# A change to a kernel

A Trainium2 kernel in Tile. Each change is traced through the code before it is run; then its result is given, and at the end why.

## The inputs

From the reference program:

~~~python
D_MODEL = 1024
BATCH = 1
SEQ = 256
DEPTH = 2
N_MIXERS = 4
HEADS_PER_GROUP = 4
GROUP_WIDTH = D_MODEL // N_MIXERS
HD = GROUP_WIDTH // HEADS_PER_GROUP
MIX_WIDTH = N_MIXERS * GROUP_WIDTH
NSA_HEADS = HEADS_PER_GROUP
NSA_CMP_LEN = 32
NSA_CMP_STRIDE = 16
NSA_CMP_HIDDEN = 4 * HD
NSA_SEL_LEN = 64
NSA_TOPK = 16
NSA_WINDOW = 512
DIFF_HEADS = HEADS_PER_GROUP
DIFF_QK_DIM = HD // 2
DIFF_V_DIM = HD
GLA_HEADS = HEADS_PER_GROUP
GLA_DK = HD // 2
GLA_DV = HD
GLA_GATE_RANK = 16
GLA_TAU = 16.0
HG_HEADS = HEADS_PER_GROUP
HG_DK = HD
HG_DV = HD
CHUNK = 64
Q_BLOCK = 128
D_FF = 7 * D_MODEL // 2
N_EXPERTS = 8
TOP_K = 2
D_FF_EXPERT = 7 * D_MODEL // 2
PLE_DIM = 256
EPS = 1e-6
NEG = -1e30
BIG = 1e30
IN_COLS = sum(IN_SPLITS)
kernel_name = 'hybrid_nsa_diff_gla_hgrn2_moe_block'
~~~

The reference program's inputs, by name, type and shape:

~~~text
x: float32 [1, 256, 1024]
p: float32 [2, 1, 256, 256]
norm_attn: float32 [2, 1024]
w_in: float32 [2, 1024, 3228]
w_out: float32 [2, 1024, 1024]
nsa_cmp_pos: float32 [2, 2, 32, 64]
nsa_cmp_w1: float32 [2, 2, 2048, 256]
nsa_cmp_w2: float32 [2, 2, 256, 64]
nsa_qk_gain: float32 [2, 4, 64]
diff_qk_gain: float32 [2, 2, 32]
diff_lambda: float32 [2, 4, 32]
diff_norm: float32 [2, 64]
gla_w_gate2: float32 [2, 16, 128]
gla_b_gate: float32 [2, 128]
gla_norm: float32 [2, 64]
hgrn_lb_logits: float32 [2, 256]
hgrn_norm: float32 [2, 64]
norm_ffn: float32 [2, 1024]
ffn_w_gate: float32 [1, 1024, 3584]
ffn_w_up: float32 [1, 1024, 3584]
ffn_w_down: float32 [1, 3584, 1024]
moe_router: float32 [1, 1024, 8]
moe_w_gate: float32 [1, 8, 1024, 3584]
moe_w_up: float32 [1, 8, 1024, 3584]
moe_w_down: float32 [1, 8, 3584, 1024]
ple_norm: float32 [2, 1024]
ple_w_gate: float32 [2, 1024, 1024]
ple_w_proj: float32 [2, 256, 1024]
~~~

## The kernel

This version passes the check below. Parts that the changes do not touch are left out, as marked.

~~~python
import math
from bisect import bisect
from contextlib import ExitStack, contextmanager
import numpy as np
import concourse.bass as bass
import concourse.tile as tile
from concourse import mybir
from concourse._compat import with_exitstack
F32 = mybir.dt.float32
F32R = mybir.dt.float32r
BF16 = mybir.dt.bfloat16
U8 = mybir.dt.uint8
I32 = mybir.dt.int32
U32 = mybir.dt.uint32
AF = mybir.ActivationFunctionType
ALU = mybir.AluOpType
AX = mybir.AxisListType
P = 128
D = 1024
NK = D // P
DEPTH = 2
EPS = 1e-6
NEG = -1e30
N_EXP = 8
NB = 7
RAW = 2048
PAR = {}
_o = 0
for _n, _w in (("lam", 128), ("dn", 64), ("gn", 64), ("rn", 64), ("lb", 512), ("cg", 6), ("pos", 32),
               ("w2", 256), ("wg2", 128), ("router", 64)):
    PAR[_n] = slice(_o, _o + _w)
    _o += _w
NPAR = _o
CF = {}
_o = 0
for _n, _w in (("ident", 128), ("esel", 3 * 10), ("rsel", 3 * 128), ("sel", 64), ("dup", 256), ("hm2", 2),
               ("hm4", 4), ("hm2m", 2), ("hm4m", 4), ("hm4s", 4), ("valid", 2), ("iota", 128), ("iota8", 8)):
    CF[_n] = slice(_o, _o + _w)
    _o += _w
NCF = _o
CB = {}
_o = 0
for _n, _w in (("ident", 128), ("causal", 128), ("cmp", 64), ("tri", 128), ("ones", 128), ("bd", 256)):
    CB[_n] = slice(_o, _o + _w)
    _o += _w
NCB = _o
QS = (((0, 1, 2, 3),), ((0, 1), (2, 3)))
W = (50.0, 58.0, 34.0, 18.0)
LEVELS = (256, 128, 64, 32, 16, 8, 4, 2)
@with_exitstack
def decoder_trunk(ctx: ExitStack, tc: tile.TileContext, A, out, stop=None, tap=None):
    nc = tc.nc
    sb = ctx.enter_context(tc.tile_pool(name="sb", bufs=1))
    ps = ctx.enter_context(tc.tile_pool(name="ps", bufs=1, space=bass.MemoryType.PSUM))
    dr = ctx.enter_context(tc.tile_pool(name="dr", bufs=1, space=bass.MemoryType.DRAM))
    BUFS = {"raw": 3, "hi": 2, "lo": 2, "x": 2, "g": 1, "par": 1, "sm": 24, "sm2": 4, "d": 2, "c": 4, "e": 2}
    MIXER = {"A2": (4, 2048), "S1": (4, 1024), "A1": (2, 1024), "k2": (3, 2048), "ll": (2, 3168), "q": (5, 4096),
             "k1": (3, 1024), "S8": (4, 8192), "at": (6, 1024), "F1": (1, 1024), "Vt": (1, 7168), "mix": (1, 8192)}
    FFN = ({"S1": (14, 1024), "hi+": (2, 8192), "lo+": (2, 8192), "raw+": (5, 8192), "S8": (2, 8192),
            "S2": (4, 2048)},
           {"hi+": (1, 8192), "lo+": (1, 8192), "S8": (2, 8192), "raw+": (8, 8192), "S1": (4, 1024),
            "S2": (6, 2048)})
    count = [0]
    turn = {}
    phase = {}
    @contextmanager
    def phase_pool(name, bufs):
        with tc.tile_pool(name=name, bufs=1, reuse_waits="tile") as pool:
            for tag, (n, size) in bufs.items():
                count[0] += 1
                pool.tile([P, size // 4], F32, name=f"{tag}_{count[0]}", tag=tag, bufs=n)
            phase.update(pool=pool, bufs={tag: n for tag, (n, _) in bufs.items()})
            turn.update(hi=-1, lo=-1)
            yield
            phase.clear()
    def T(tag, shape, dt=F32, keep=False):
        count[0] += 1
        name = f"{tag}_{count[0]}"
        if phase and tag + "+" in phase["bufs"] and not keep:
            n = BUFS[tag] + phase["bufs"][tag + "+"]
            turn[tag] = (turn.get(tag, -1) + 1) % n
            if turn[tag] >= BUFS[tag]:
                return phase["pool"].tile(shape, dt, name=name, tag=tag + "+", bufs=n - BUFS[tag])
        if tag in BUFS:
            return sb.tile(shape, dt, name=name, tag=tag, bufs=BUFS[tag])
        return phase["pool"].tile(shape, dt, name=name, tag=tag, bufs=phase["bufs"][tag])
    def PS(tag, shape, dt=F32):
        count[0] += 1
        return ps.tile(shape, dt, name=f"p{tag}_{count[0]}", tag="p" + tag, bufs=BUFS[tag])
    V, S, G, PE = nc.vector, nc.scalar, nc.gpsimd, nc.tensor
    def f(ap):
        return ap.bitcast(F32)
    def act_copy(o, i, scale=1.0):
        return S.activation(o, i, AF.Copy, scale=scale)
    plan = []
    def plan_layer(i):
# ... lines 97 to 102 left out
        plan.extend(A["w_out"][i, t] for t in range(4))
        ends.append(len(plan))
        plan.extend((A["p"][i], A["ple_proj"][i]))
        if i == 0:
# ... lines 107 to 110 left out
        else:
            gu = [(e, b) for e in range(N_EXP) for b in range(NB)]
            for n, (e, b) in enumerate(gu):
                plan.extend(A["moe_gu"][e, b, t] for t in range(4))
                if n:
                    e1, b1 = gu[n - 1]
                    plan.extend(A["moe_dn"][e1, 2 * b1 + t] for t in range(2))
            plan.extend(A["moe_dn"][N_EXP - 1, 2 * (NB - 1) + t] for t in range(2))
        plan.extend(A["ple_gate"][i, t] for t in range(4))
        ends.append(len(plan))
    ends = []
    for i in range(DEPTH):
        plan_layer(i)
    ring = []
    at = [0, 0]
    def load_next():
        if at[0] < len(plan):
            src = plan[at[0]]
            n = src.shape[1]
            t = T("raw", [P, RAW], keep=bisect(ends, at[0]) != bisect(ends, at[1]))
            nc.sync.dma_start(t[:, :n], src)
            ring.append(t[:, :n])
            at[0] += 1
    def pop():
        while at[0] < min(at[1] + BUFS["raw"] + phase["bufs"].get("raw+", 0) - 1, len(plan)) or at[0] <= at[1]:
            load_next()
        at[1] += 1
        return ring.pop(0)
    last = {}
    def split(x, o_hi, o_lo, note=True):
        a = act_copy(o_hi, x)
        b = V.tensor_tensor(o_lo, x, f(o_hi), op=ALU.subtract)
        if note:
            last.update(act=a, dve=b)
        return a, b
    ready = []
    fence = {}
    def ahead(n, parts=2):
        ready.extend([pop_split(parts) for _ in range(n)])
    def hold():
        fence.update(last)
    def after(ins, eng):
        if eng in fence:
            tc.add_manual_dep(ins.ins, fence[eng].ins.name,
                              mybir.DependencyInfo(mybir.DependencyClass.NoSync, mybir.DependencyReason.DATA),
                              reason="order")
    def pop_split(parts=2):
        if ready:
            return ready.pop(0)
        r = pop()
        n = r.shape[1]
        hi, lo = T("hi", [P, RAW], F32R)[:, :n], T("lo", [P, RAW], F32R)[:, :n]
        for c in range(0, n, n // parts):
            cs = slice(c, c + n // parts)
            a, b = split(r[:, cs], hi[:, cs], lo[:, cs], False)
            after(a, "act")
            after(b, "dve")
        return hi, lo
    def mm3(o, lh, ll, rh, rl, start, stop):
        PE.matmul(o, lh, rh, start=start, stop=False)
        PE.matmul(o, lh, rl, start=False, stop=False)
        PE.matmul(o, ll, rh, start=False, stop=stop)
    def mm(o, l, r, start=True, stop=True):
        PE.matmul(o, l, r, start=start, stop=stop, skip_group_check=True)
    h = sb.tile([P, 2, D], F32, name="h")
    cf = sb.tile([P, NCF], F32, name="cf")
    nc.sync.dma_start(h[:, 0, :], A["x"][0])
    nc.sync.dma_start(cf[:, :P], A["const_f"][:, :P])
    one = sb.tile([P, 1], F32, name="one")
    V.memset(one, 1.0)
    ident = cf[:, CF["ident"]]
    def transpose(o, i):
        PE.transpose(o, i, ident[:i.shape[0], :i.shape[0]])
    mhalf = sb.tile([P, 8], F32, name="mhalf")
    V.memset(mhalf, -0.5)
    def rstd(ss, n, w):
        r = T("sm", [P, w])
        V.tensor_scalar(r[:n], ss[:n], EPS, None, op0=ALU.add)
        G.tensor_tensor(r[:n], r[:n], mhalf[:n, :w], op=ALU.pow)
        return r
    def gain_row(name, i):
        g = T("g", [P, D])
        src = A[name]
        nc.scalar.dma_start(g, bass.AP(tensor=src.tensor, offset=src.offset + i * D, ap=[[0, P], [1, D]]))
        return g
    def norm(g, cn, x, t):
        ss = T("sm", [P, 2])
        for q in range(2):
            cols = slice(q * 512, (q + 1) * 512)
            S.activation(cn[:, t, cols], h[:, t, cols], AF.Square, scale=1.0 / 32.0, accum_out=ss[:, q:q + 1])
        rs = T("sm", [P, 1])
        V.scalar_tensor_tensor(rs, ss[:, 0:1], EPS, ss[:, 1:2], op0=ALU.add, op1=ALU.add)
        G.tensor_tensor(rs, rs, mhalf[:, :1], op=ALU.pow)
        for q in range(2):
            cols = slice(q * 512, (q + 1) * 512)
            V.scalar_tensor_tensor(cn[:, t, cols], h[:, t, cols], rs, g[:, cols], op0=ALU.mult, op1=ALU.mult)
            transposed(cn, t, q, *x)
    def two():
        return T("x", [P, NK, 256], F32R), T("x", [P, NK, 256], F32R)
    def transposed(x, t, q, xh, xl):
        pt = PS("e", [P, 4, P])
        for c in range(4):
            transpose(pt[:, c, :], x[:, t, (4 * q + c) * P:(4 * q + c + 1) * P])
        split(pt, xh[:, 4 * q:4 * q + 4, t * P:(t + 1) * P], xl[:, 4 * q:4 * q + 4, t * P:(t + 1) * P])
    g_next = gain_row("norm_attn", 0)
    nc.sync.dma_start(h[:, 1, :], A["x"][1])
    cb = sb.tile([P, NCB], BF16, name="cb")
    msk = sb.tile([P, 7, 64], U8, name="msk")
    tcat = sb.tile([P, 9 * P], F32R, name="tcat")
    identb = cb[:, CB["ident"]]
    def late_consts():
        nc.scalar.dma_start(cf[:, P:], A["const_f"][:, P:])
        nc.scalar.dma_start(cb, A["const_b"])
        tf = T("S8", [P, 9 * P + 7 * 64])
        nc.scalar.dma_start(tf, A["const_t"])
        V.tensor_copy(tcat, tf[:, :9 * P])
        V.tensor_copy(msk.rearrange("p a b -> p (a b)"), tf[:, 9 * P:])
    def product_part(acc, q, xh, xl, w=None, ts=(0, 1)):
        wh, wl = [v.rearrange("p (k n) -> p k n", k=2) for v in w or pop_split()]
        for t in ts:
            for kk in range(2):
                for n in range(2):
                    k = 2 * q + kk
                    mm3(acc[t][n], xh[:, k, t * P:(t + 1) * P], xl[:, k, t * P:(t + 1) * P],
                        wh[:, kk, n * 512:(n + 1) * 512], wl[:, kk, n * 512:(n + 1) * 512],
                        k == 0, k == NK - 1)
                yield 1.3
    def now(stream):
        while True:
            try:
                next(stream)
            except StopIteration as e:
                return e.value
    def weave(*streams):
        left = {n: [g, 0.0, total] for n, (g, total) in enumerate(streams)}
        values = [None] * len(streams)
        while left:
            for n in sorted(left, key=lambda n: left[n][1] / left[n][2]):
                try:
                    w = next(left[n][0])
                except StopIteration as e:
                    values[n] = e.value
                    del left[n]
                    break
                if w:
                    left[n][1] += w
                    break
            else:
                raise RuntimeError("the streams wait for each other")
        return values
    def mixers(i, g_attn):
        lam_init = 0.8 - 0.6 * math.exp(-0.3 * i)
        par = T("par", [P, NPAR])
        if i == 0:
            load_next()
            load_next()
        nc.scalar.dma_start(par, A["params"][i])
        if i == 0:
            late_consts()
        cg = par[:, PAR["cg"]]
        cn = T("S8", [P, 2, D])
        xh, xl = two()
        ahead(2)
        for t in range(2):
            norm(g_attn, cn, (xh, xl), t)
        Vt = T("Vt", [P, 2, 896])
        mix = T("mix", [P, 2, D])
        v_slc, v_win, d_v, g_v, r_i = 0, 64, 128, 384, 640
        dup = cf[:, CF["dup"]]
        def t_group():
            acc = [PS("d", [P, 424]) for _ in range(2)]
            for q in range(2):
                yield from t_part(acc, q, (0, 1))
            return acc
        def t_part(acc, q, ts, w=None):
            wh, wl = [v.rearrange("p (k n) -> p k n", k=4) for v in w or pop_split()]
            for kk in range(4):
                for t in ts:
                    k = 4 * q + kk
                    mm3(acc[t], xh[:, k, t * P:(t + 1) * P], xl[:, k, t * P:(t + 1) * P],
                        wh[:, kk, :], wl[:, kk, :], k == 0, k == NK - 1)
                yield 0.55 * len(ts)
        def c_pair():
            wh, wl = pop_split()
            wh = wh.rearrange("p (k n) -> p k n", k=NK)
            wl = wl.rearrange("p (k n) -> p k n", k=NK)
            o = PS("d", [P, 2, 256])
            for c in range(2):
                for k in range(NK):
                    mm3(o[:, c, :], wh[:, k, c * P:(c + 1) * P], wl[:, k, c * P:(c + 1) * P],
                        xh[:, k, :], xl[:, k, :], k == 0, k == NK - 1)
                    if k % 4 == 3:
                        yield 1.3
            return o
        gz = T("S8", [P, 2, 2, 396])
        z, ls = gz[:, 0], gz[:, 1]
        gl = T("sm2", [P, 2, 16])
        acc = [PS("d", [P, 424]) for _ in range(2)]
        w = [pop_split() for _ in range(2)]
        for t in range(2):
            for q in range(2):
                now(t_part(acc, q, (t,), w[q]))
            V.tensor_copy(gl[:, t, :], acc[t][:, 268:284])
            act_copy(z[:, t, :268], acc[t][:, :268])
# ... lines 315 to 321 left out
        pst = PS("c", [P, 2, 10])
        o = now(c_pair())
        sq = T("S1", [P, 256])
        S.activation(sq, o[:, 0, :], AF.Square)
# ... lines 326 to 329 left out
        act_copy(kv, o[:, 1, :])
        o = now(c_pair())
        sq = T("A2", [P, 2, 256])
        S.activation(sq, o, AF.Square)
# ... lines 334 to 363 left out
        def spread(dst, src, m, n):
            V.tensor_tensor(dst, src.unsqueeze(1).to_broadcast([P, n, 256]),
                            m.unsqueeze(2).to_broadcast([P, n, 256]), op=ALU.mult)
# ... lines 367 to 381 left out
        qn = T("q", [P, 4, 256])
        rn = now(queries(2, mgn, cf[:, CF["hm2m"]], 64.0 ** -0.5, [qn, qn]))
        pd = PS("e", [P, 2, 256])
        for j in range(2):
# ... lines 386 to 396 left out
        for j in range(2):
            for l in range(16):
                if l % 8 == 0:
                    w1 = pop().rearrange("p (l n) -> p l n", n=256)
                gq = 2 * j + l % 2
                PE.matmul(ph[32 * gq:32 * gq + 32, :], Xc[:, j, l, :], w1[:, l % 8, :],
                          start=l < 2, stop=l >= 14, skip_group_check=True)
        hs = T("S1", [P, 256])
        V.tensor_copy(hs, ph)
# ... lines 406 to 410 left out
        S.activation(sg, pht, AF.Exp, scale=-1.0)
# ... lines 412 to 434 left out
        S.activation(kcT, pkc, AF.Copy, scale=cg[:, 2:3])
# ... lines 436 to 446 left out
        S.activation(ls, ls, AF.Exp, scale=-1.0)
        S.activation(ls, ls, AF.Ln, bias=one)
# ... lines 449 to 453 left out
        if i > 0:
# ... lines 455 to 462 left out
            S.activation(ls[:, :, :256], zf, AF.Ln)
        lh, ll = T("ll", [P, 2, 396], F32R), T("ll", [P, 2, 396], F32R)
        split(ls, lh, ll)
        pk = PS("c", [P, 2, 256])
        for c in range(2):
# ... lines 468 to 471 left out
        def finish(m, t, po):
            osl = mix[:, t, m * 256:(m + 1) * 256].rearrange("p (h d) -> p h d", d=64)
            s2 = T("F1", [P, 4, 64])
            S.activation(s2, po, AF.Square, scale=0.125)
            ss = T("sm", [P, 4])
            V.tensor_reduce(ss, s2, axis=AX.X, op=ALU.add)
            rs = rstd(ss, P, 4)
            if m == 1:
                V.tensor_tensor(osl, po, ngain.unsqueeze(1).to_broadcast([P, 4, 64]), op=ALU.mult)
            else:
                V.tensor_tensor(osl, po, osl, op=ALU.mult)
            V.tensor_tensor(osl, osl, rs.unsqueeze(2).to_broadcast([P, 4, 64]), op=ALU.mult)
        ngain = T("sm2", [P, 64])
        S.mul(ngain, par[:, PAR["dn"]], 1.0 - lam_init)
        def scores(qs, heads, t, ka):
            o = PS("c", [P, len(heads), (t + 1) * P])
            for a, hd in enumerate(heads):
                mm(o[:, a, :], qs[:, hd, t * P:(t + 1) * P], ka[:, :(t + 1) * P], True, False)
                mm(o[:, a, t * P:], identb, cb[:, CB["causal"]], False, True)
            return o
        def softmax(o, sc):
            n = o.shape[1]
            mx = T("sm", [P, 4])[:, :n]
            V.tensor_reduce(mx, o, axis=AX.X, op=ALU.max)
            V.scalar_tensor_tensor(mx, mx, -1.0, sc, op0=ALU.mult, op1=ALU.mult)
            p = T("A2", [P, n, o.shape[2]])
            sm = T("sm", [P, 4])[:, :n]
            for a in range(n):
# ... lines 500 to 504 left out
        def turned(t, p, on_act):
            n = p.shape[1]
            pt = PS("c", [P, n, t + 1, P])
            for a in range(n):
                for kb in range(t + 1):
                    transpose(pt[:, a, kb, :], p[:, a, kb * P:(kb + 1) * P])
            s = T("A2", [P, n, t + 1, P])
            if on_act:
                act_copy(s, pt)
            else:
                V.tensor_copy(s, pt)
            return s
        def weighted(po, s, vof):
            for a in range(s.shape[1]):
                for kb in range(s.shape[2]):
                    mm(po[:, a, :], s[:, a, kb, :], vof(a, kb), kb == 0, kb == s.shape[2] - 1)
        def nsa_cmp(t):
            osl = mix[:, t, 0:256].rearrange("p (h d) -> p h d", d=64)
            pc = PS("c", [P, 4, 32])
            for a in range(4):
                mm(pc[:, a, :], qn[:, a, t * P:(t + 1) * P], kcT, True, False)
                mm(pc[:, a, :], identb, cb[:, CB["cmp"]][:, t * 32:(t + 1) * 32], False, True)
            p, r = softmax(pc, rn[:, t, :])
            V.tensor_tensor(r, r, nsg[:, t, :, 0], op=ALU.mult)
# ... lines 529 to 559 left out
        def differential(t, c, hs):
# ... lines 561 to 563 left out
            W = T("A1", [P, n, (t + 1) * P])
# ... lines 565 to 588 left out
        def halves(ap, B):
            return ap.rearrange("p (b s r) -> p b s r", s=2, r=B // 2)
        def decays(c):
            src = slice(268, 396) if c == 0 else slice((c - 1) * P, c * P)
            E = T("S8", [P, 8, 256])
            sc = 1.0 / 16.0 if c == 0 else 1.0
            for t in range(2):
                for n in range(2):
                    o = PS("e", [P, 4, P])
                    r = tcat[:, (t + 4 * n) * P:(t + 4 * n + 4) * P]
                    mm(o, lh[:, t, src], r, True, False)
                    mm(o, ll[:, t, src], r, False, True)
                    if t == 0:
                        S.activation(E[:, 4 * n:4 * n + 4, :P], o, AF.Exp, scale=sc)
# ... lines 603 to 607 left out
                    yield 0.5
            kk = kg[:, 0, :] if c == 0 else kr[:, c - 1, :]
            for n, B in enumerate(LEVELS):
                lo = halves(E[:, n, :], B)[:, :, 0, :]
                G.tensor_tensor(lo, lo, halves(kk, B)[:, :, 0, :], op=ALU.mult)
            return E
        def head_pair(E, q, d):
            Z = T("S8", [P, 2, 8, P])
            for n, B in enumerate(LEVELS):
                r = B // 2
                up = halves(E[:, n, :], B)[:, :, 1, :].unsqueeze(1).to_broadcast([P, 2, 256 // B, r])
# ... lines 619 to 622 left out
            for t in range(2):
                V.tensor_tensor(at_[t], ident.unsqueeze(1).to_broadcast([P, 2, P]),
                                d[:, t, :].unsqueeze(2).to_broadcast([P, 2, P]), op=ALU.mult)
                for ns in ((7, 6, 5, 4), (3, 2, 1)):
                    pl = PS("e", [P, len(ns), 2, 64])
                    for j, n in enumerate(ns):
                        mm(pl[:, j, :, :], E[:, n, t * P:(t + 1) * P], Z[:, :, n, t * 64:(t + 1) * 64])
                    for j, n in enumerate(ns):
                        B = LEVELS[n]
# ... lines 632 to 641 left out
        def linear_out(m, at4, vcol, ts=(0, 1)):
            for t in ts:
                po = PS("e", [P, 4, 64])
                for a in range(4):
                    at_ = at4[a // 2]
                    vs = slice(vcol + a * 64, vcol + a * 64 + 64)
                    if t:
                        mm(po[:, a, :], at_[2][:, a % 2, :], Vt[:, 0, vs], True, False)
                    mm(po[:, a, :], at_[t][:, a % 2, :], Vt[:, t, vs], t == 0, True)
                finish(m, t, po)
                yield 1.5
        done = set()
        dq = [T("q", [P, 4, 256]) for _ in range(2)]
        qg, qr = T("q", [P, 4, 256]), T("q", [P, 4, 256])
# ... lines 656 to 658 left out
        def dense():
            rd.append((yield from queries(4, mgd, cf[:, CF["hm4m"]], 32.0 ** -0.5, dq)))
            done.add("dq")
            o = yield from c_pair()
            V.tensor_copy(kg[:, 0, :], o[:, 0, :])
            spread(qg, o[:, 1, :], cf[:, CF["hm4s"]], 4)
            V.scalar_tensor_tensor(self_g, o[:, 1, :], 32.0 ** -0.5, kg[:, 0, :], op0=ALU.mult, op1=ALU.mult)
            done.add("g")
            o = yield from c_pair()
            for c in range(2):
# ... lines 669 to 678 left out
            V.tensor_copy(d0, pd0)
            done.add("r")
            acc = yield from t_group()
            for t in range(2):
                act_copy(Vt[:, t, 140:564], acc[t])
            done.add("T1")
            acc = yield from t_group()
            for t in range(2):
# ... lines 687 to 689 left out
            gain(2, "gn")
            done.add("T2")
            acc = yield from t_group()
            for t in range(2):
                act_copy(Vt[:, t, 732:], acc[t][:, :164])
                silu(mix[:, t, 768:], acc[t][:, 164:420])
            gain(3, "rn")
            done.add("dense")
        def silu(o, x):
            S.activation(o, x, AF.Exp, scale=-1.0)
            G.tensor_scalar(o, o, 1.0, None, op0=ALU.add)
            V.reciprocal(o, o)
            V.tensor_tensor(o, o, x, op=ALU.mult)
        def gain(m, nm):
            sl = mix[:, :, m * 256:(m + 1) * 256].rearrange("p t (h d) -> p t h d", d=64)
            G.tensor_tensor(sl, sl, par[:, PAR[nm]].unsqueeze(1).unsqueeze(1).to_broadcast([P, 2, 4, 64]),
                            op=ALU.mult)
        def softmaxes():
# ... lines 708 to 713 left out
            for n in range(len(units) + 2):
                if n < len(units):
                    u = units[n]
                    if u[0] is differential:
                        yield from need("dq")
                        yield from need("T1")
                    going.append(u[0](*u[1:]))
                for w in sorted(going[max(0, n - 2):n + 1], key=going.index, reverse=True):
                    yield next(w)
            done.add("softmaxes")
        def linear():
            yield from need("g")
            E = yield from decays(0)
# ... lines 727 to 729 left out
            E = yield from decays(1)
            yield from need("T2")
            yield from linear_out(2, (a0, a1), g_v)
            done.add("gla")
            a0 = yield from head_pair(E, qr[:, 0:2, :], d0[:, :, 4:6])
            E = yield from decays(2)
            a1 = yield from head_pair(E, qr[:, 2:4, :], d0[:, :, 6:8])
            return a0, a1
        def need(what):
            while what not in done:
                yield 0
        mh, ml, oacc = [], [], []
        def turn_part(q, t):
            pt = PS("d", [P, 2, P])
            for c in range(2):
                transpose(pt[:, c, :], mix[:, t, (2 * q + c) * P:(2 * q + c + 1) * P])
            ks, tk = slice(2 * q, 2 * q + 2), slice(t * P, (t + 1) * P)
            split(pt, mh[0][:, ks, tk], ml[0][:, ks, tk])
        def project(q):
            for t in range(2):
                turn_part(q, t)
            return product_part(oacc, q, mh[0], ml[0])
        def outputs():
            yield from need("softmaxes")
            yield from need("dense")
            mh.append(T("x", [P, NK, 256], F32R))
            ml.append(T("x", [P, NK, 256], F32R))
            oacc.extend([PS("c", [P, 512]) for _ in range(2)] for _ in range(2))
            yield from project(0)
            yield from project(1)
            yield from need("gla")
            yield from project(2)
        g_ffn = gain_row("norm_ffn", i)
        _, _, (a0, a1), _ = weave((dense(), W[0]), (softmaxes(), W[1]), (linear(), W[2]), (outputs(), W[3]))
        w = pop_split()
        for t in range(2):
            now(linear_out(3, (a0, a1), r_i, (t,)))
            turn_part(3, t)
            now(product_part(oacc, 3, mh[0], ml[0], w, (t,)))
        if tap:
            tap(i, "mix", mix)
        return par, g_ffn, oacc
    def layer(i, g_attn):
        with phase_pool(f"mixers{i}", MIXER):
            given = mixers(i, g_attn)
        with phase_pool(f"ffn{i}", FFN[i]):
            return feed_forward(i, *given)
    def feed_forward(i, par, g_ffn, acc):
        ahead((4, 3)[i], 4)
        pTh, pTl = [v.rearrange("p (k n) -> p k n", k=2) for v in pop_split()]
        wh, wl = pop_split()
        wh = wh.rearrange("p (k n) -> p k n", k=2)
        wl = wl.rearrange("p (k n) -> p k n", k=2)
        cn, pp = T("S8", [P, 2, D]), T("S8", [P, 2, D])
        xh, xl = two()
        for t in range(2):
            add_to_h(acc, t)
            norm(g_ffn, cn, (xh, xl), t)
            for n in range(2):
                o = PS("d", [P, 512])
                for k in range(2):
                    mm3(o, pTh[:, k, t * P:(t + 1) * P], pTl[:, k, t * P:(t + 1) * P],
                        wh[:, k, n * 512:(n + 1) * 512], wl[:, k, n * 512:(n + 1) * 512], k == 0, k == 1)
                act_copy(pp[:, t, n * 512:(n + 1) * 512], o)
        hold()
        if tap:
            tap(i, "h1", h)
        g_ple = gain_row("ple_norm", i)
        if i == 0:
            acc = ffn(xh, xl)
        else:
            acc = None
            moe(cn, xh, xl, par)
        cn = T("S8", [P, 2, D])
        xh, xl = two()
        ahead(2)
        for t in range(2):
            if acc:
                add_to_h(acc, t)
            norm(g_ple, cn, (xh, xl), t)
            if t == 0:
                hold()
        if tap:
            tap(i, "h2", h)
        g_attn = gain_row("norm_attn", i + 1) if i + 1 < DEPTH else None
        acc = [[PS("c", [P, 512]) for _ in range(2)] for _ in range(2)]
        for qs in QS[i]:
            w = [pop_split() for _ in qs]
            for t in range(2):
                for q, wq in zip(qs, w):
                    now(product_part(acc, q, xh, xl, wq, (t,)))
        for t in range(2):
            for n in range(2):
                cols = slice(n * 512, (n + 1) * 512)
                gs = T("S2", [P, 512])
                last = S.activation(gs, acc[t][n], AF.Sigmoid)
                V.tensor_tensor(gs, gs, pp[:, t, cols], op=ALU.mult)
                V.tensor_tensor(h[:, t, cols], h[:, t, cols], gs, op=ALU.add)
                if i + 1 == DEPTH:
                    nc.sync.dma_start(out[t][:, cols], h[:, t, cols])
        if i + 1 < DEPTH:
            p = S.preload_act_table_set(ACT_SET)
            tc.add_manual_dep(p.ins, last.ins.name, mybir.DependencyInfo(mybir.DependencyClass.NoSync,
                              mybir.DependencyReason.DATA), reason="table")
        if tap:
            tap(i, "h3", h)
        return g_attn
    def add_to_h(acc, t):
        for n in range(2):
            hs = h[:, t, n * 512:(n + 1) * 512]
            V.tensor_tensor(hs, hs, acc[t][n], op=ALU.add)
    def lower_bound(par):
        l0, l1 = par[:, PAR["lb"]][:, :256], par[:, PAR["lb"]][:, 256:]
        m, p0, lb = (T("S1", [P, 256]) for _ in range(3))
        V.tensor_tensor(m, l0, l1, op=ALU.max)
        V.tensor_tensor(p0, l0, m, op=ALU.subtract)
        S.activation(p0, p0, AF.Exp)
        V.tensor_tensor(lb, l1, m, op=ALU.subtract)
        S.activation(lb, lb, AF.Exp)
        V.tensor_tensor(m, p0, lb, op=ALU.add)
        V.reciprocal(m, m)
        V.tensor_tensor(p0, p0, m, op=ALU.mult)
        V.tensor_tensor(lb, lb, m, op=ALU.mult)
        V.tensor_tensor(lb, p0, lb, op=ALU.add)
        V.tensor_tensor(lb, lb, p0, op=ALU.subtract)
        return lb
    def ffn(xh, xl):
        acc = [[PS("c", [P, 512]) for _ in range(2)] for _ in range(2)]
        pend = []
        def down(n):
            w = [[v.rearrange("p (k n) -> p k n", k=2) for v in pop_split()] for _ in range(n)]
            u = [pend.pop(0) for _ in range(2 * n)]
            for t in range(2):
                for j, (hh, hl) in enumerate(u):
                    wh, wl = w[j // 2]
                    for n in range(2):
                        mm3(acc[t][n], hh[:, t * P:(t + 1) * P], hl[:, t * P:(t + 1) * P],
                            wh[:, j % 2, n * 512:(n + 1) * 512], wl[:, j % 2, n * 512:(n + 1) * 512],
                            done[t] == 0, done[t] == 27)
                    done[t] += 1
        done = [0, 0]
        def gate_up():
            wh, wl = pop_split()
            wh = wh.rearrange("p (g k n) -> p g k n", g=2, k=NK)
            wl = wl.rearrange("p (g k n) -> p g k n", g=2, k=NK)
            o = PS("d", [P, 2, 256])
            for g in range(2):
                for k in range(NK):
                    mm3(o[:, g, :], wh[:, g, k, :], wl[:, g, k, :], xh[:, k, :], xl[:, k, :],
                        k == 0, k == NK - 1)
            s = T("S1", [P, 256])
            S.activation(s, o[:, 0, :], AF.Silu)
            V.tensor_tensor(s, s, o[:, 1, :], op=ALU.mult)
            hh, hl = T("S1", [P, 256], F32R), T("S1", [P, 256], F32R)
            split(s, hh, hl)
            pend.append((hh, hl))
        for f2 in range(12):
            gate_up()
            gate_up()
            down(1)
        for _ in range(4):
            gate_up()
        down(2)
        return acc
    def moe(cn, xh, xl, par):
        r2 = T("S1", [P, NK, 16], F32R)
        rt = par[:, PAR["router"]].rearrange("p (k e) -> p k e", e=8)
        split(rt, r2[:, :, :8], r2[:, :, 8:])
        pr = PS("e", [16, 256])
        for k in range(NK):
            for n, x in enumerate((xh, xl)):
                mm(pr, r2[:, k, :], x[:, k, :], k + n == 0, k + n == NK)
        prs = T("S1", [16, 256])
        act_copy(prs, pr)
        pl = PS("e", [P, 2, 16])
        for t in range(2):
            transpose(pl[:, t, :], prs[:, t * P:(t + 1) * P])
        lg = sb.tile([P, 2, 8], F32, name="lg")
        pls = T("sm2", [P, 2, 8])
        V.tensor_copy(pls, pl[:, :, 8:])
        V.tensor_tensor(lg, pl[:, :, :8], pls, op=ALU.add)
        mx = sb.tile([P, 2, 8], F32, name="mx")
        ix = sb.tile([P, 2, 8], U32, name="ix")
        ixf = sb.tile([P, 2, 8], F32, name="ixf")
        wt = sb.tile([P, 2, 2], F32, name="wt")
        comb = sb.tile([P, 2, 8], F32, name="comb")
        oh = sb.tile([P, 2, 2, 8], F32, name="oh")
        pos = sb.tile([P, 2, 8], F32, name="pos")
        iota8 = cf[:, CF["iota8"]]
        for t in range(2):
            V.max(mx[:, t, :], lg[:, t, :])
            V.max_index(ix[:, t, :], mx[:, t, :], lg[:, t, :])
        V.tensor_copy(ixf, ix)
        V.tensor_tensor(oh, iota8.unsqueeze(1).unsqueeze(1).to_broadcast([P, 2, 2, 8]),
                        ixf[:, :, :2].unsqueeze(3).to_broadcast([P, 2, 2, 8]), op=ALU.is_equal)
        ohb = sb.tile([P, 2, 8], BF16, name="ohb")
        V.tensor_tensor(ohb, oh[:, :, 0, :], oh[:, :, 1, :], op=ALU.add)
        pp = PS("e", [P, 3, 8])
        tri, ones = cb[:, CB["tri"]], cb[:, CB["ones"]]
        mm(pp[:, 0, :], tri, ohb[:, 0, :])
        mm(pp[:, 1, :], ones, ohb[:, 0, :], True, False)
        mm(pp[:, 1, :], tri, ohb[:, 1, :], False, True)
        mm(pp[:, 2, :], ones, ohb[:, 0, :], True, False)
        mm(pp[:, 2, :], ones, ohb[:, 1, :], False, True)
        V.scalar_tensor_tensor(pos, pp[:, :2, :], 1.0, ohb, op0=ALU.add, op1=ALU.mult)
        V.tensor_scalar(pos, pos, -1.0, None, op0=ALU.add)
        most = sb.tile([P, 1], F32, name="most")
        V.tensor_reduce(most, pp[:, 2, :], axis=AX.X, op=ALU.max)
        over = sb.tile([P, 1], I32, name="over")
        V.tensor_scalar(over, most, float(P), None, op0=ALU.is_gt)
        iota = cf[:, CF["iota"]]
        def weights():
            V.tensor_tensor(wt[:, :, 1], mx[:, :, 1], mx[:, :, 0], op=ALU.subtract)
            S.activation(wt[:, :, 1], wt[:, :, 1], AF.Exp)
            V.tensor_scalar(wt[:, :, 0], wt[:, :, 1], 1.0, None, op0=ALU.add)
            V.reciprocal(wt[:, :, 0], wt[:, :, 0])
            V.tensor_tensor(wt[:, :, 1], wt[:, :, 1], wt[:, :, 0], op=ALU.mult)
            for t in range(2):
                V.tensor_scalar(comb[:, t, :], oh[:, t, 0, :], wt[:, t, 0:1], None, op0=ALU.mult)
                V.scalar_tensor_tensor(comb[:, t, :], oh[:, t, 1, :], wt[:, t, 1:2], comb[:, t, :],
                                       op0=ALU.mult, op1=ALU.add)
# ... lines 951 to 971 left out
        hid, acc = {}, {}
        def gate_up(e, b):
            gh, gl = xg[e]
            o = [PS("c", [P, 512]) for _ in range(2)]
            for g in range(2):
                for q in range(2):
                    wh, wl = pop_split(1 if (e, b) > (0, 0) else 2)
                    wh = wh.rearrange("p (k n) -> p k n", k=4)
                    wl = wl.rearrange("p (k n) -> p k n", k=4)
                    for kk in range(4):
                        k = 4 * q + kk
                        mm3(o[g], gh[:, k, :], gl[:, k, :], wh[:, kk, :], wl[:, kk, :],
                            k == 0, k == NK - 1)
            s = T("S2", [P, 512])
            S.activation(s, o[0], AF.Silu)
            V.tensor_tensor(s, s, o[1], op=ALU.mult)
            hid[e, b] = s
        def down(e, b):
            s = hid.pop((e, b))
            pt = PS("e", [P, 4, P])
            for c in range(4):
                transpose(pt[:, c, :], s[:, c * P:(c + 1) * P])
            hh, hl = T("S2", [P, 4, P], F32R), T("S2", [P, 4, P], F32R)
            split(pt, hh, hl)
            if b == 0:
                acc[e] = [PS("d", [P, 512]) for _ in range(2)]
            for q in range(2):
                wh, wl = pop_split(1 if (e, b) > (0, 0) else 2)
                wh = wh.rearrange("p (k n) -> p k n", k=2)
                wl = wl.rearrange("p (k n) -> p k n", k=2)
                for kk in range(2):
                    c = 2 * q + kk
                    for n in range(2):
                        mm3(acc[e][n], hh[:, c, :], hl[:, c, :], wh[:, kk, n * 512:(n + 1) * 512],
                            wl[:, kk, n * 512:(n + 1) * 512], b == 0 and c == 0, b == NB - 1 and c == 3)
            if b == NB - 1:
                scatter(e)
        def scatter(e):
            st = sel.pop(e)
            y = []
            for n in range(2):
                y.append((T("S2", [P, 512], F32R), T("S2", [P, 512], F32R)))
                split(acc[e][n], *y[n])
            for t in range(2):
                for n in range(2):
                    o = PS("e", [P, 512])
                    mm(o, st[:, t, :], y[n][0], True, False)
                    mm(o, st[:, t, :], y[n][1], False, True)
                    hs = h[:, t, n * 512:(n + 1) * 512]
                    V.scalar_tensor_tensor(hs, o, comb[:, t, e:e + 1], hs, op0=ALU.mult, op1=ALU.add)
        weights()
        spill(cn, pos, comb, over)
        last = None
        for e in range(N_EXP):
            for b in range(NB):
# ... lines 1027 to 1029 left out
                if b == 4 and e + 1 < N_EXP:
                    gather(e + 1)
                gate_up(e, b)
                if last is not None:
                    down(*last)
                last = (e, b)
        down(*last)
    def spill(cn, pos, comb, over):
        iota = cf[:, CF["iota"]]
        rv = nc.values_load(over[0:1, 0:1], min_val=0, max_val=1)
        with tc.If(rv > 0):
            pd = dr.tile([N_EXP, P, 4], F32, name="slots")
            pk = sb.tile([P, N_EXP, 4], F32, name="pk")
# ... lines 1043 to 1045 left out
            nc.sync.dma_start(pd.rearrange("e p c -> p e c"), pk)
            with tc.For_i(0, N_EXP, 1) as e:
                pc = T("sm", [P, 1, 4])
                nc.sync.dma_start(pc, pd[bass.ds(e, 1)].rearrange("e p c -> p e c"))
# ... lines 1050 to 1101 left out
    ACT_SET = "natural_log_exp_and_others"
    S.preload_act_table_set(ACT_SET)
    g = g_next
    for i in range(DEPTH):
        g = layer(i, g)
T_COLS = ((2460, 2716), (640, 652), (1932, 1948), (448, 512), (576, 640), (1164, 1420), (1676, 1932),
          (1948, 2204), (2716, 2972), (2972, 3228))
C_COLS = ((384, 448), (512, 576), (256, 320), (320, 384), (908, 1164), (0, 256), (652, 908), (1548, 1676),
          (1420, 1548), (2204, 2460))
def _constants():
    r = np.arange(P)
    cf = np.zeros((P, NCF), np.float32)
    cf[:, CF["ident"]] = np.eye(P)
    esel = np.zeros((P, 3, 10), np.float32)
    rsel = np.zeros((P, 3, P), np.float32)
    row = 0
    for c, w in enumerate((64, 32, 32)):
        for b in range(P // w):
            esel[b * w:(b + 1) * w, c, row] = 1.0 / w
# ... lines 1121 to 1140 left out
    cb = np.zeros((P, NCB), np.float32)
    cb[:, CB["ident"]] = np.eye(P)
    cb[:, CB["causal"]] = np.where(r[None] <= r[:, None], 0.0, NEG)
    ok = np.zeros((P, 2, 32), bool)
    for t in range(2):
        for n in range(15):
            ok[:, t, n] = 16 * n + 31 <= t * P + r
    ok[:, 0, 0] = True
    cb[:, CB["cmp"]] = np.where(ok, 0.0, NEG).reshape(P, 64)
    cb[:, CB["tri"]] = r[:, None] < r[None]
    cb[:, CB["ones"]] = 1.0
    cb[:, CB["bd"]] = np.repeat(np.eye(4), 32, 0).repeat(64, 1)
    m = np.zeros((P, 7, 64), np.float32)
    for n, B in enumerate(LEVELS[1:]):
        i = r[r % B >= B // 2]
        m[:, n] = (r[:, None] // B == i[None] // B) & (r[:, None] % B < B // 2)
    def seg(B, tok):
        t = np.zeros((P, P), np.float32)
        for i in range(P):
            g = tok + i
            mid = g // B * B + B // 2
            lo, up = (mid, g) if g >= mid else (g + 1, mid - 1)
            for s in range(max(lo - tok, 0), min(up - tok, P - 1) + 1):
                t[s, i] = 1.0
        return t
    tc_ = np.stack([seg(256, 0)] + [seg(B, 0) for B in LEVELS[1:]] + [seg(256, P)], 1)
    return cf, cb.astype(ml_dtypes.bfloat16), np.concatenate([tc_.reshape(P, -1), m.reshape(P, -1)], 1)
def _layout(x, p, norm_attn, w_in, w_out, nsa_cmp_pos, nsa_cmp_w1, nsa_cmp_w2, nsa_qk_gain, diff_qk_gain,
# ... lines 1169 to 1171 left out
    L = DEPTH
# ... lines 1173 to 1183 left out
    def pairs(w):
        s = w.shape[:-2]
        return c(np.moveaxis(w.reshape(*s, w.shape[-2] // 256, 2, P, D), -3, -2).reshape(*s, -1, P, RAW))
    o["w_out"] = pairs(w_out)
    o["cmp_w1"] = c(nsa_cmp_w1.reshape(L, 2, 2, 8, P, 256).transpose(0, 1, 2, 4, 3, 5).reshape(L, 4, P, RAW))
# ... lines 1189 to 1193 left out
    mg = np.empty((N_EXP, NB, 2, 2, P, 4, 512), moe_w_gate.dtype)
    for g, w in enumerate((moe_w_gate[0], moe_w_up[0])):
        mg[:, :, g] = w.reshape(N_EXP, 2, 4, P, NB, 512).transpose(0, 4, 1, 3, 2, 5)
    o["moe_gu"] = mg.reshape(N_EXP, NB, 4, P, RAW)
# ... lines 1198 to 1220 left out
def kernel(**inputs):
    import concourse.bacc as _bacc
    from concourse.bass_utils import run_bass_kernel_spmd as _run
    ins = _layout(**{k: np.asarray(v) for k, v in inputs.items()})
    nc = _bacc.Bacc("TRN2", target_bir_lowering=False, num_devices=1, dynamic_dma_scratch_size=1024)
    arrays, args = {}, {}
    for name, a in ins.items():
        arrays[f"in_{name}_dram"] = a
        args[name] = nc.dram_tensor(f"in_{name}_dram", a.shape, mybir.dt.from_np(a.dtype),
                                    kind="ExternalInput").ap()
    out = nc.dram_tensor("out_0_dram", (2, P, D), F32, kind="ExternalOutput").ap()
    with tile.TileContext(nc, schedule_with_timeline_sim=True) as tc:
        decoder_trunk(tc, args, out)
    r = _run(nc, [arrays], core_ids=[0])
    return r.results[0]["out_0_dram"].reshape(1, 256, D)
~~~

## The check

Each version is built for the chip and then run in the instruction-level simulator with its race detector on. The run must end, and the outputs must be finite and agree with the reference within bounds. A version can fail by a data race, a semaphore race, a deadlock, NaN or inf, wrong values, a read of memory that it has not written, or a refusal by the build. The simulator fills memory that was never written with NaN and refuses most reads of bytes that still belong to an earlier tile. Tile gives a tile its slot at its first write; tiles of one tag take their slots in the order in which the code first writes them, while other ready work may be reordered; a deadlock over slots is found when the kernel is built. The race detector takes semaphore waits and drains, with what follows from them, as order. Queue order serves between TensorE's matmuls and transposes, except in the row-tile case below; on another engine it does not order a compute instruction's write after an earlier compute instruction's read, whatever the distance. It also counts as data races, when nothing orders them, two engines on one PSUM bank and 32-partition quadrant, reads included; two matmuls from different row tiles of one tiling mode into one bank and quadrant; and two Pool instructions in which different Q7 cores both read or both write the same 16 partitions, the cores being counted from each operand's start partition. A wait on an engine's compute instruction covers its earlier compute instructions. Most reads of SBUF or PSUM bytes last written under another tensor's name are refused, padding included.

## Change 1, to the kernel above

~~~diff
--- before.py
+++ after.py
@@ -44,7 +44,8 @@
     CB[_n] = slice(_o, _o + _w)
     _o += _w
 NCB = _o
-QS = (((0, 1, 2, 3),), ((0, 1), (2, 3)))
+TURNS = (((0, 0), (0, 1), (0, 2), (0, 3), (1, 0), (1, 1), (1, 2), (1, 3)),
+         ((0, 0), (0, 1), (0, 2), (1, 0), (1, 1), (1, 2), (0, 3), (1, 3)))
 W = (50.0, 58.0, 34.0, 18.0)
 LEVELS = (256, 128, 64, 32, 16, 8, 4, 2)
 @with_exitstack
@@ -149,11 +150,24 @@
         ready.extend([pop_split(parts) for _ in range(n)])
     def hold():
         fence.update(last)
+    def follow(ins, before):
+        tc.add_manual_dep(ins.ins, before.ins.name,
+                          mybir.DependencyInfo(mybir.DependencyClass.NoSync, mybir.DependencyReason.DATA),
+                          reason="order")
     def after(ins, eng):
         if eng in fence:
-            tc.add_manual_dep(ins.ins, fence[eng].ins.name,
-                              mybir.DependencyInfo(mybir.DependencyClass.NoSync, mybir.DependencyReason.DATA),
-                              reason="order")
+            follow(ins, fence[eng])
+    @contextmanager
+    def in_order():
+        line.append(None)
+        yield
+        line.clear()
+    line = []
+    def pe(ins):
+        if line:
+            if line[0]:
+                follow(ins, line[0])
+            line[0] = ins
     def pop_split(parts=2):
         if ready:
             return ready.pop(0)
@@ -167,11 +181,11 @@
             after(b, "dve")
         return hi, lo
     def mm3(o, lh, ll, rh, rl, start, stop):
-        PE.matmul(o, lh, rh, start=start, stop=False)
-        PE.matmul(o, lh, rl, start=False, stop=False)
-        PE.matmul(o, ll, rh, start=False, stop=stop)
+        pe(PE.matmul(o, lh, rh, start=start, stop=False))
+        pe(PE.matmul(o, lh, rl, start=False, stop=False))
+        pe(PE.matmul(o, ll, rh, start=False, stop=stop))
     def mm(o, l, r, start=True, stop=True):
-        PE.matmul(o, l, r, start=start, stop=stop, skip_group_check=True)
+        pe(PE.matmul(o, l, r, start=start, stop=stop, skip_group_check=True))
     h = sb.tile([P, 2, D], F32, name="h")
     cf = sb.tile([P, NCF], F32, name="cf")
     nc.sync.dma_start(h[:, 0, :], A["x"][0])
@@ -180,7 +194,7 @@
     V.memset(one, 1.0)
     ident = cf[:, CF["ident"]]
     def transpose(o, i):
-        PE.transpose(o, i, ident[:i.shape[0], :i.shape[0]])
+        pe(PE.transpose(o, i, ident[:i.shape[0], :i.shape[0]]))
     mhalf = sb.tile([P, 8], F32, name="mhalf")
     V.memset(mhalf, -0.5)
     def rstd(ss, n, w):
@@ -228,8 +242,8 @@
     def product_part(acc, q, xh, xl, w=None, ts=(0, 1)):
         wh, wl = [v.rearrange("p (k n) -> p k n", k=2) for v in w or pop_split()]
         for t in ts:
-            for kk in range(2):
-                for n in range(2):
+            for n in range(2):
+                for kk in range(2):
                     k = 2 * q + kk
                     mm3(acc[t][n], xh[:, k, t * P:(t + 1) * P], xl[:, k, t * P:(t + 1) * P],
                         wh[:, kk, n * 512:(n + 1) * 512], wl[:, kk, n * 512:(n + 1) * 512],
@@ -273,6 +287,8 @@
         ahead(2)
         for t in range(2):
             norm(g_attn, cn, (xh, xl), t)
+        if i:
+            follow(S.preload_act_table_set(ACT_SET), last["act"])
         Vt = T("Vt", [P, 2, 896])
         mix = T("mix", [P, 2, D])
         v_slc, v_win, d_v, g_v, r_i = 0, 64, 128, 384, 640
@@ -802,7 +818,7 @@
             moe(cn, xh, xl, par)
         cn = T("S8", [P, 2, D])
         xh, xl = two()
-        ahead(2)
+        ahead((2, 1)[i])
         for t in range(2):
             if acc:
                 add_to_h(acc, t)
@@ -813,24 +829,19 @@
             tap(i, "h2", h)
         g_attn = gain_row("norm_attn", i + 1) if i + 1 < DEPTH else None
         acc = [[PS("c", [P, 512]) for _ in range(2)] for _ in range(2)]
-        for qs in QS[i]:
-            w = [pop_split() for _ in qs]
-            for t in range(2):
-                for q, wq in zip(qs, w):
-                    now(product_part(acc, q, xh, xl, wq, (t,)))
+        w = [pop_split() for _ in range(4)]
+        with in_order():
+            for t, q in TURNS[i]:
+                now(product_part(acc, q, xh, xl, w[q], (t,)))
         for t in range(2):
             for n in range(2):
                 cols = slice(n * 512, (n + 1) * 512)
                 gs = T("S2", [P, 512])
-                last = S.activation(gs, acc[t][n], AF.Sigmoid)
+                S.activation(gs, acc[t][n], AF.Sigmoid)
                 V.tensor_tensor(gs, gs, pp[:, t, cols], op=ALU.mult)
                 V.tensor_tensor(h[:, t, cols], h[:, t, cols], gs, op=ALU.add)
                 if i + 1 == DEPTH:
                     nc.sync.dma_start(out[t][:, cols], h[:, t, cols])
-        if i + 1 < DEPTH:
-            p = S.preload_act_table_set(ACT_SET)
-            tc.add_manual_dep(p.ins, last.ins.name, mybir.DependencyInfo(mybir.DependencyClass.NoSync,
-                              mybir.DependencyReason.DATA), reason="table")
         if tap:
             tap(i, "h3", h)
         return g_attn
@@ -856,17 +867,17 @@
     def ffn(xh, xl):
         acc = [[PS("c", [P, 512]) for _ in range(2)] for _ in range(2)]
         pend = []
-        def down(n):
+        def down(n, turns=None):
             w = [[v.rearrange("p (k n) -> p k n", k=2) for v in pop_split()] for _ in range(n)]
             u = [pend.pop(0) for _ in range(2 * n)]
-            for t in range(2):
-                for j, (hh, hl) in enumerate(u):
-                    wh, wl = w[j // 2]
-                    for n in range(2):
-                        mm3(acc[t][n], hh[:, t * P:(t + 1) * P], hl[:, t * P:(t + 1) * P],
-                            wh[:, j % 2, n * 512:(n + 1) * 512], wl[:, j % 2, n * 512:(n + 1) * 512],
-                            done[t] == 0, done[t] == 27)
-                    done[t] += 1
+            for t, j in turns or [(t, j) for t in range(2) for j in range(2 * n)]:
+                hh, hl = u[j]
+                wh, wl = w[j // 2]
+                for n in range(2):
+                    mm3(acc[t][n], hh[:, t * P:(t + 1) * P], hl[:, t * P:(t + 1) * P],
+                        wh[:, j % 2, n * 512:(n + 1) * 512], wl[:, j % 2, n * 512:(n + 1) * 512],
+                        done[t] == 0, done[t] == 27)
+                done[t] += 1
         done = [0, 0]
         def gate_up():
             wh, wl = pop_split()
@@ -887,9 +898,12 @@
             gate_up()
             gate_up()
             down(1)
-        for _ in range(4):
+        gate_up()
+        gate_up()
+        with in_order():
             gate_up()
-        down(2)
+            gate_up()
+            down(2, ((0, 0), (0, 1), (0, 2), (1, 0), (0, 3), (1, 1), (1, 2), (1, 3)))
         return acc
     def moe(cn, xh, xl, par):
         r2 = T("S1", [P, NK, 16], F32R)
~~~

### Trace

1. The hunks, in the diff's order:
- `QS` becomes `TURNS`, lists of (t, q).
- `follow`, `in_order`, `line` and `pe` are added. They record NoSync edges between instructions.
- `mm3`, `mm` and `transpose` pass their TensorE instruction through `pe`.
- `product_part` swaps its `n` and `kk` loops (PSUM tiles `acc[t][n]`).
- `mixers` gains a table preload when `i` is 1.
- `ahead((2, 1)[i])` pops one block fewer early at layer 1 (tags `hi`, `lo`, `raw`).
- The gate product pops four weight blocks first, then runs `TURNS[i]` inside `in_order`.
- The preload at the end of `feed_forward` and its local `last` go.
- `down` takes `turns`.
- The last two `gate_up` calls and `down(2, ...)` run inside `in_order`.

2. `pe` and `line`. Outside a block `line` is `[]`, so `if line:` is false and nothing is done. `line.append(None)` makes `[None]`, which is truthy. The first matmul skips `follow` and stores itself, and each later one gets an edge from the one before. `line.clear()` ends it. `line = []` is bound before any call. Can an edge point backwards? Each goes from an earlier traced TensorE instruction to a later one, so the edges agree with code order. They carry no semaphore, and both ends are on one engine. `follow` uses `.ins` and `.ins.name`, as `after` does on what ScalarE and VectorE instructions return. The text shows no TensorE result used so before, which is a small unknown about the builder. No transpose is called inside either block.

3. `product_part`. With q=0: n=0 runs k=0 (start) and k=1, then n=1 runs k=0 (start) and k=1. With q=3 the last k is 7, where `k == NK - 1` stops. Each `acc[t][n]` is `[P, 512]` fp32, which is 2048 bytes, one whole bank. Does a start clear another open group's bits? The Trainium skill's PSUM page says a first matmul clears the bank it writes and only that bank, and the four groups hold four banks. The yields stay at two per t with weight 1.3, so `weave` sees the same totals. Closed by the one-bank tiles.

4. The preload in `mixers`. `last["act"]` is the dict of `decoder_trunk`. It is filled by `split` with `note` true, called from `transposed`. The calls just before are `norm` for t=1, q=1. `pop_split` passes `False`, so it does not overwrite it. Could `last` be a local of `mixers`? No printed line there assigns it; left-out lines cannot be judged. `ACT_SET` is set before the loop that calls `layer`.

5. Table contents. At layer 1 the instructions between the previous layer's Sigmoid and the preload are Square and Copy. The preload follows the last norm split, which depends through `h` on the Sigmoid results. Could an Exp run with the wrong set? The ScalarE page says a back-end pass puts a load before every activation that needs one. The preload therefore chooses which set is loaded and when, not whether an Exp runs with a set that holds it. In `feed_forward` the removed preload was the sole user of the local `last`, and `hold` reads the outer dict. Nothing dangles.

6. Layer 0 gate product. `hi` has 2 slots and `hi+` 2, so four blocks fit at once. `TURNS[0]` gives t=0 the q order 0,1,2,3 and then the same for t=1. Starts come at q=0 and stops at q=3 for both. First writes of tag `pc` go `acc[0][0]`, `acc[0][1]`, `acc[1][0]`, `acc[1][1]`. Their slots come free as `add_to_h(acc, 0)` and then `add_to_h(acc, 1)` read the old accumulators. Neither read waits on the new product.

7. Layer 1 gate product. `FFN[1]` has `"hi+": (1, 8192)`, so there are 2+1=3 `hi` slots and 3 `lo` slots, while `w` holds four blocks. Does w[3] wait for ever? Its turn number equals that of w[0], so it lands on the same tag.
- Turn 2: the single `hi+` slot must be released by w[0].
- Turn 0: w[0] and w[1] hold the two `hi` slots, and w[0]'s release is enough.
- Turn 1: w[0] and w[2] hold them, and again w[0] is enough.

`lo` turns alongside. Readers of w[0] are turns (0,0) and (1,0).

8. Follow the chain: (0,0), (0,1), (0,2), (1,0), (1,1), (1,2), (0,3), (1,3). Through position six it needs only w[0], w[1] and w[2]. After (1,0) w[0] is released, w[3]'s splits run on ScalarE and VectorE, and (0,3) at position seven reads them. All readers of w[0] precede the first reader of w[3]. Had (0,3) stood fourth, as in `TURNS[0]`, the chain would have closed a cycle; here it does not.

9. Does (1,0) itself need something behind w[3]? It needs `xh` and `xl` for t=1, from `norm` at t=1: `h`, `cn`, tag `pe` and the splits. `after` orders w[1] to w[3] behind the norm splits held at t=0, never the reverse. The splits of w[3] come after those of `norm` in code, and no later tile of `hi` or `lo` queues behind w[3]. The sigmoids of t=0 wait for (0,3), and nothing (1,0) needs waits for them. That suspicion falls.

10. `ahead` at layer 1 leaves one block in `ready`. The comprehension takes that block first and then pops three. The `ple_gate` entries are popped in the same order, and `ends` and `keep` depend only on positions in `plan`. w[0] to w[2] take slots whose last readers are MoE matmuls, which need none of the new blocks.

11. `down`. The name `n` is rebound by the inner loop, but `w`, `u` and the default list are built before it; for n=1 the list is (0,0),(0,1),(1,0),(1,1), the old order. The last call gives t=0 the j order 0,1,2,3 and t=1 likewise. `done[t]` goes 24 to 27, so the stop falls on j=3 for each t: 12·2+4=28. `wh, wl = w[j // 2]` indexes 0 and 1.

12. The `in_order` block in `ffn`. The chain is `gate_up`, `gate_up`, then the downs. Four pending units need 8 S1 tiles for hh and hl plus 4 for s, 12 of 14. The two `pd` slots are freed by ScalarE and VectorE reads of earlier gate-ups. `hi` has four slots: two for these gate-ups and two for the down blocks, which take the slots of the two gate-ups before. Those are unchained, but need nothing from the block. The t=1, j=0 turn before (0,3) reads hh and hl of a unit still held. No cycle.

13. Weighing: no new operand, memory or shape appears, and data dependencies still get their semaphores from the framework. The riskiest access is w[3]'s write into the slot of w[0] at layer 1. It is closed by `(1, 0)` standing before `(0, 3)` in `TURNS[1]`. Accumulation order changes only between banks. What remains is the builder's handling of TensorE results as edge ends and the left-out lines of `mixers`. The forecast is that it passes.

Verdict before the run: it passes the check (chance of passing: 88 in 100).

### Result

The version passed the check.

## Why change 1 passed

A near version deadlocked:

~~~text
DeadlockException: Deadlock detected!
Tile hi_2789_14640 (needed by I-14642, InstActivation from kernel.py::93) is waiting for a slot of tag 'hi+' of pool 'ffn1' (bufs=1); all of that tag's slots are held by hi_2771_14574.
If the tiles on a line above must be live at the same time, raise bufs= for their tag or give some of them another tag.
  line 1244, in kernel: with tile.TileContext(nc, schedule_with_timeline_sim=True) as tc:
~~~

From that version to this one:

~~~diff
--- before.py
+++ after.py
@@ -45,4 +45,6 @@
     _o += _w
 NCB = _o
+TURNS = (((0, 0), (0, 1), (0, 2), (0, 3), (1, 0), (1, 1), (1, 2), (1, 3)),
+         ((0, 0), (0, 1), (0, 2), (1, 0), (1, 1), (1, 2), (0, 3), (1, 3)))
 W = (50.0, 58.0, 34.0, 18.0)
 LEVELS = (256, 128, 64, 32, 16, 8, 4, 2)
@@ -241,6 +243,6 @@
         wh, wl = [v.rearrange("p (k n) -> p k n", k=2) for v in w or pop_split()]
         for t in ts:
-            for kk in range(2):
-                for n in range(2):
+            for n in range(2):
+                for kk in range(2):
                     k = 2 * q + kk
                     mm3(acc[t][n], xh[:, k, t * P:(t + 1) * P], xl[:, k, t * P:(t + 1) * P],
@@ -830,6 +832,6 @@
         w = [pop_split() for _ in range(4)]
         with in_order():
-            for q in range(8):
-                now(product_part(acc, q % 4, xh, xl, w[q % 4], (q // 4,)))
+            for t, q in TURNS[i]:
+                now(product_part(acc, q, xh, xl, w[q], (t,)))
         for t in range(2):
             for n in range(2):
~~~

Layer 1 is the tight place. `FFN[1]` has `"hi+": (1, 8192)`, so `BUFS["hi"]` 2 plus 1 gives three `hi` slots, while `w = [pop_split() for _ in range(4)]` takes four. w[3] comes three turns after w[0], so it falls on the same tag and needs w[0]'s release. The readers of w[0] are (0,0) and (1,0).

The chain in `in_order` makes every matmul follow the one before. `TURNS[1]` places `(1, 0)` fourth and `(0, 3)` seventh, so w[0] is read out before anything needs w[3].

The near version ran `for q in range(8)` with `q % 4` and `q // 4`, putting (0,3) fourth and (1,0) fifth. There (0,3) needed w[3]'s split, the split needed w[0]'s slot, and w[0]'s last reader (1,0) was chained behind (0,3). The message agrees: `hi_2789_14640`, needed by an `InstActivation`, waits for `hi+` with `bufs=1`, held by `hi_2771_14574`. These are w[3] and w[0]: the names lie 18 apart, and from w[0]'s `hi` tile the code draws 1 name for its `lo`, 8 in the two `norm` calls, 4 for `acc`, 4 for w[1] and w[2], and then w[3]'s `hi`. Layer 0 has four slots, so `TURNS[0]` may finish t=0 first.

The deciding rule is in the message and code: a tile waits until its tag's slot is released, so no order edge may put that release behind the waiting tile's reader.

On a chip. No chip run of this version is shown, and a pass in the simulator leaves that open.

The trace in hindsight. Steps 7 and 8 decided it: three slots for four blocks, and `(1, 0)` before `(0, 3)`. The near version's message confirms the cycle that step 8 described for (0,3) in fourth place, and its tag `hi+` with `bufs=1` fits the turn 2 case of step 7.

The pass settles step 2's doubt that a TensorE result can be the end of such an edge, and step 4's doubt about left-out lines of `mixers` hiding `last`. Step 12's slot counts, 12 of 14 `S1` and four `hi`, recount correctly.

To carry over. When order edges chain matmuls whose weight tiles outnumber their slots, list which earlier tile's slot each late tile takes, and check that all chained readers of the earlier one precede the first reader of the late one.
